# A change to a kernel

A Trainium2 kernel in Tile. Each change is traced through the code before it is run; then its result is given, and at the end why.

## The inputs

From the reference program:

~~~python
D_MODEL = 1024
BATCH = 1
SEQ = 256
DEPTH = 2
CHUNK = 64
D_POOL = D_MODEL // 4
POOL_WINDOWS = (2, 4, 8, 16)
N_POOL_GROUPS = len(POOL_WINDOWS)
POOL_GROUP = D_POOL // N_POOL_GROUPS
D_GMLP = 3 * D_MODEL // 8
GMLP_HEADS = 4
GMLP_HEAD_DIM = D_GMLP // GMLP_HEADS
GMLP_BLOCK = 128
D_CONV = D_MODEL - D_POOL - D_GMLP
CONV_WIDTH = 31
D_MIX = D_POOL + D_GMLP + D_CONV
D_IN = D_POOL + 2 * D_GMLP + 2 * D_CONV
D_FF = 2816
N_EXPERTS = 8
TOP_K = 2
D_FF_EXPERT = 3584
N_DENSE = (DEPTH + 1) // 2
N_MOE = DEPTH // 2
EPS = 1e-6
kernel_name = "hybrid_pool_gmlp_conv_moe_trunk"
_drawn_inputs = setup_inputs
def setup_inputs(seed: int = 0) -> dict:
    key = jax.random.key(seed)
    k = jax.random.split(key, 26)
    f32 = jnp.float32
    nrm = lambda kk, shape, s: jax.random.normal(kk, shape, f32) * s
    return {
        "x": nrm(k[0], (BATCH, SEQ, D_MODEL), 1.0),
        "norm1_g": 1.0 + nrm(k[1], (DEPTH, D_MODEL), 0.05),
        "w_in": nrm(k[2], (DEPTH, D_MODEL, D_IN), D_MODEL ** -0.5),
        "pool_w": nrm(k[3], (DEPTH, N_POOL_GROUPS, POOL_GROUP, POOL_GROUP), POOL_GROUP ** -0.5),
        "pool_scale": 1.0 + nrm(k[4], (DEPTH, D_POOL), 0.1),
        "gm_norm_g": 1.0 + nrm(k[5], (DEPTH, D_GMLP), 0.05),
        "gm_ws": nrm(k[6], (DEPTH, GMLP_HEADS, GMLP_BLOCK, GMLP_BLOCK), 0.5 * GMLP_BLOCK ** -0.5),
        "gm_b": 1.0 + nrm(k[7], (DEPTH, GMLP_HEADS, GMLP_BLOCK), 0.1),
        "conv_dw_w": nrm(k[8], (DEPTH, CONV_WIDTH, D_CONV), CONV_WIDTH ** -0.5),
        "conv_dw_b": nrm(k[9], (DEPTH, D_CONV), 0.02),
        "conv_ln_g": 1.0 + nrm(k[10], (DEPTH, D_CONV), 0.05),
        "conv_ln_b": nrm(k[11], (DEPTH, D_CONV), 0.02),
        "conv_pw_w": nrm(k[12], (DEPTH, D_CONV, D_CONV), D_CONV ** -0.5),
        "conv_pw_b": nrm(k[13], (DEPTH, D_CONV), 0.02),
        "w_out": nrm(k[14], (DEPTH, D_MIX, D_MODEL), D_MIX ** -0.5),
        "norm2_g": 1.0 + nrm(k[15], (DEPTH, D_MODEL), 0.05),
        "ffn_wg": nrm(k[16], (N_DENSE, D_MODEL, D_FF), D_MODEL ** -0.5),
        "ffn_wu": nrm(k[17], (N_DENSE, D_MODEL, D_FF), D_MODEL ** -0.5),
        "ffn_wd": nrm(k[18], (N_DENSE, D_FF, D_MODEL), D_FF ** -0.5),
        "moe_router": nrm(k[19], (N_MOE, D_MODEL, N_EXPERTS), D_MODEL ** -0.5),
        "moe_wg": nrm(k[20], (N_MOE, N_EXPERTS, D_MODEL, D_FF_EXPERT), D_MODEL ** -0.5),
        "moe_wu": nrm(k[21], (N_MOE, N_EXPERTS, D_MODEL, D_FF_EXPERT), D_MODEL ** -0.5),
        "moe_wd": nrm(k[22], (N_MOE, N_EXPERTS, D_FF_EXPERT, D_MODEL), D_FF_EXPERT ** -0.5),
        "final_g": 1.0 + nrm(k[23], (D_MODEL,), 0.05),
    }
def setup_inputs(seed=0):
    import zlib
    import numpy as np
    out = dict(_drawn_inputs(seed))
    spreads = {}
    factors = {}
    for name, (base, spread) in spreads.items():
        noise = np.random.default_rng([zlib.crc32(name.encode()), seed]).standard_normal(out[name].shape)
        drawn = base * np.exp(spread * noise) if base else spread * noise
        out[name] = __import__('jax').numpy.asarray(drawn.astype(out[name].dtype))
    for name, factor in factors.items():
        out[name] = (out[name] * factor).astype(out[name].dtype)
    return out
~~~

## The kernel

This version passes the check below. Parts that the changes do not touch are left out, as marked.

~~~python
from contextlib import ExitStack
import numpy as np
import concourse.bass as bass
import concourse.tile as tile
from concourse import mybir
from concourse._compat import with_exitstack
F32 = mybir.dt.float32
F32R = mybir.dt.float32r
I32 = mybir.dt.int32
AF = mybir.ActivationFunctionType
ALU = mybir.AluOpType
AX = mybir.AxisListType
P = 128
D = 1024
S = 256
NT = 2
DEPTH = 2
KD = D // P
DC = 384
NCT = DC // P
HEADS = 4
HD = DC // HEADS
CW = 31
DPOOL = 256
DFF = 2816
NFC = DFF // 256
E = 8
DFE = 3584
NEC = DFE // 512
EPS = 1e-6
QW = 1024
WINDOWS = (2, 4, 8, 16)
HALO = 16
GROUPS = (("c0", 256), ("c1", 256), ("c2", 256), ("a", DPOOL), ("v", DC), ("u", DC))
LOOKAHEAD = 4
RAW = 2048
NRAW = 14
POOLED = 'vvvppppppvppvvvvppvvpp'
ZQ = 3
NSIDE = 12
FILL = [(11, 0), (4, 0), (1, 0), (21, 0), (0, 0), (0, 0), (18, 7), (0, 13), (0, 3), (11, 13), (1, 0), (0, 0), (0, 0), (0, 0), (3, 0), (6, 0), (99, 99)]
PC_DW = 0
PC_DWB = PC_DW + NCT * CW
PC_LNG = PC_DWB + NCT
PC_LNB = PC_LNG + NCT
PC_PWB = PC_LNB + NCT
PC_PS = PC_PWB + NCT
PC_GMB = PC_PS + 2
PC_N = PC_GMB + HEADS
CC_ID = 0
CC_TRI = CC_ID + P
CC_IOTA = CC_TRI + P
CC_LT = CC_IOTA + P
CC_N = CC_LT + E * E
CM_F = 0
CM_H = CM_F + 4 * P
CM_P = CM_H + 4 * HALO
CM_N = CM_P + 4 * HALO
class Stream:
# ... lines 60 to 77 left out
    def loads(self, upto):
        while self.loaded < min(upto, len(self.pieces)):
            self.tiles[self.loaded] = self.load(self.pieces[self.loaded])
            self.loaded += 1
    def pump(self, ahead=LOOKAHEAD, pool=False):
        while self.cut < min(self.freed + ahead, len(self.units)):
            i, off, n, last, whole = self.units[self.cut]
            src = self.tiles[i][:, off:off + n]
            self.parts[self.cut] = src if whole else self.split(src, n, pool)
            self.cut += 1
            if last and not whole:
                self.loads(i + 1 + NRAW)
    def get(self):
        self.used += 1
        return self.parts.pop(self.used - 1)
    def done(self, pool=False):
        i, _, _, last, whole = self.units[self.freed]
        self.freed += 1
        if last and whole:
            self.loads(i + 1 + NRAW)
        self.pump(pool=pool)
@with_exitstack
def trunk_kernel(ctx, tc, x_in, w_in, w_out, ffn_gu, ffn_d, moe_g, moe_u, moe_d, router,
                 params, gains, gm_gain, gm_wsT, pool_w, conv_pw, consts, pool_m, out):
    nc = tc.nc
    PS = bass.MemoryType.PSUM
    con = ctx.enter_context(tc.tile_pool(name="con", bufs=1))
    raw = ctx.enter_context(tc.tile_pool(name="raw", bufs=NRAW))
    spl = ctx.enter_context(tc.tile_pool(name="spl", bufs=LOOKAHEAD))
    acc = ctx.enter_context(tc.tile_pool(name="acc", bufs=4, space=PS))
    gup = ctx.enter_context(tc.tile_pool(name="gup", bufs=2, space=PS))
    tpp = ctx.enter_context(tc.tile_pool(name="tpp", bufs=2, space=PS))
    wk = ctx.enter_context(tc.tile_pool(name="wk", bufs=2))
    hp = ctx.enter_context(tc.tile_pool(name="hp", bufs=1))
    ctx.enter_context(tc.manual_schedule())
    V, A, G, T = nc.vector, nc.scalar, nc.gpsimd, nc.tensor
    def load(src):
        w = raw.tile([P, RAW], F32, tag="raw", name="wraw")
        nc.sync.dma_start(out=w[:, :src.shape[1]], in_=src)
        return w
    def split(src, n, pool):
        hi = spl.tile([P, QW], F32R, tag="whi", name="whi")
        lo = spl.tile([P, QW], F32R, tag="wlo", name="wlo")
        A.activation(hi[:, :n], src, AF.Copy)
        (G if pool else V).tensor_tensor(out=lo[:, :n], in0=src, in1=hi[:, :n], op=ALU.subtract)
        return hi, lo
# ... lines 124 to 126 left out
        for _, width in GROUPS:
# ... lines 128 to 139 left out
    def expert_chunks(opening):
        ch = []
        last = E * NEC
        for i in range(last + 1):
            per = 1 if i >= last - 1 else 2
            if i < last:
                ch += [(w[i // NEC, i % NEC], [QW] * 4, bool(i) or w is moe_u or not opening, per) for w in (moe_g, moe_u)]
            if i:
                ch.append((moe_d[(i - 1) // NEC, (i - 1) % NEC], [QW] * 3 + [512] * 2 if i == last else [QW] * 4,
                           True, per))
        return ch
    W = Stream(load, split, chunks + expert_chunks(True))
    cst = con.tile([P, CC_N], F32, name="cst")
    A.dma_start(out=cst[:], in_=consts)
# ... lines 154 to 156 left out
    x = con.tile([P, NT, D], F32, name="x")
    def load_x(t):
        for hf in range(2):
            nc.sync.dma_start(out=x[:, t, hf * 512:(hf + 1) * 512],
                              in_=x_in[t * P:(t + 1) * P, hf * 512:(hf + 1) * 512])
    par = con.tile([P, DEPTH, PC_N], F32, name="par")
    mh = con.tile([P, 1], F32, name="mh")
    V.memset(mh[:], -0.5)
    one = con.tile([P, 1], F32, name="one")
    V.memset(one[:], 1.0)
    ones = one[:].broadcast_to([P, P])
    rt = con.tile([P, KD, E], F32, name="rt")
    sel = con.tile([P, NT, E], F32, name="sel")
    gate = con.tile([P, NT, E], F32, name="gate")
    pos = con.tile([P, NT, E], F32, name="pos")
    def split_x(ps, hi, lo):
        A.activation(hi, ps, AF.Copy)
        V.tensor_tensor(out=lo, in0=ps, in1=hi, op=ALU.subtract)
    def mm3(ps, xh, xl, wh, wl, start, stop):
        T.matmul(ps, xh, wh, start=start, stop=False)
        T.matmul(ps, xh, wl, start=False, stop=False)
        T.matmul(ps, xl, wh, start=False, stop=stop)
    def mm_halves(ps, xh, xl, w, k0, n):
        for kk in range(n):
            k = k0 + kk
            for hf in range(2):
                sl = slice(kk * 512 + hf * 256, kk * 512 + (hf + 1) * 256)
                o = ps[:, hf * 256:(hf + 1) * 256]
                T.matmul(o, xh[:, k, :], w[0][:, sl], start=(k == 0 and hf == 0), stop=False, skip_group_check=True)
                T.matmul(o, xh[:, k, :], w[1][:, sl], start=False, stop=False, skip_group_check=True)
                T.matmul(o, xl[:, k, :], w[0][:, sl], start=False, stop=(k == KD - 1), skip_group_check=True)
    def mm_unit(ps, xh, xl, w, k0, n, width, last=KD, started=False):
        for kk in range(n):
            sl = slice(kk * width, (kk + 1) * width)
            k = k0 + kk
            mm3(ps, xh[:, k, :], xl[:, k, :], w[0][:, sl], w[1][:, sl],
                k == 0 and not started, k == last - 1)
    def rsqrt(dst, src, scalar1, op0):
        V.tensor_scalar(out=dst, in0=src, scalar1=scalar1, scalar2=EPS, op0=op0, op1=ALU.add)
        G.tensor_tensor(out=dst, in0=dst, in1=mh[:], op=ALU.pow)
    def gain(i):
        g = wk.tile([P, D], F32, tag="gain", name="gain", bufs=2)
        nc.sync.dma_start(out=g[:], in_=gains[i:i + 1, :].broadcast_to([P, D]))
        return g
    def transposes(src, n):
        ps = tpp.tile([P, 4, P], F32, tag="tp", name="tps")
        for j in range(n):
            T.transpose(ps[:, j, :], src[:, j * P:(j + 1) * P], ident)
        return ps
    def rms_start(t, hold=None):
        hs = hold[0][t] if hold else [wk.tile([P, 512], F32, tag="h", name="h", bufs=3) for _ in range(2)]
        return hs, wk.tile([P, 2], F32, tag="ss", name="ss"), hold and hold[1]
    def rms_half(t, hf, state, add=None):
        hs, ss, g = state
        sl = slice(hf * 512, (hf + 1) * 512)
        xs = x[:, t, sl]
        if add is not None:
            V.tensor_tensor(out=xs, in0=add[:], in1=xs, op=ALU.add)
        if g:
            V.tensor_tensor(out=hs[hf][:], in0=xs, in1=g[:, sl], op=ALU.mult)
        A.activation(add[:] if g else hs[hf][:], xs, AF.Square, scale=1.0 / 32.0, accum_out=ss[:, hf:hf + 1])
    def rms_root(state):
        ss = state[1]
        rsqrt(ss[:, 0:1], ss[:, 0:1], ss[:, 1:2], ALU.add)
    def rms_end(t, g, state):
        hs, ss, left = state
        if left:
            return hs, ss
        for hf in range(2):
            sl = slice(hf * 512, (hf + 1) * 512)
            V.scalar_tensor_tensor(out=hs[hf][:], in0=x[:, t, sl], scalar=ss[:, 0:1], in1=g[:, sl],
                                   op0=ALU.mult, op1=ALU.mult)
        return hs
    def rms(t, g, add=None, hold=None):
        state = rms_start(t, hold)
        for hf in range(2):
            rms_half(t, hf, state, add and add[hf])
        rms_root(state)
        return rms_end(t, g, state)
    def across(name, t, shape=(KD, P), dtype=F32R):
        return hp.tile([P, *shape], dtype, tag="%s%d" % (name, t), name=name)
    def flipper():
        hh, hl = [None] * NT, [None] * NT
        def put(t, hs):
            hh[t], hl[t] = across("hh", t), across("hl", t)
            for q in range(2):
                ps = transposes(hs[q], 4)
                split_x(ps[:], hh[t][:, 4 * q:4 * q + 4, :], hl[t][:, 4 * q:4 * q + 4, :])
        return hh, hl, put
    def small_loads(l, mx, stage):
        if stage == 0:
            if l == 0:
                nc.sync.dma_start(out=par[:], in_=params)
            mx.gm_g = mx.pool.tile([P, DC], F32, name="gm_g")
            nc.sync.dma_start(out=mx.gm_g[:], in_=gm_gain[l:l + 1, :].broadcast_to([P, DC]))
            mx.wsT = mx.pool.tile([P, HEADS, P], F32, name="wsT")
            nc.sync.dma_start(out=mx.wsT[:], in_=gm_wsT[l])
        else:
            mx.cm = mx.pool.tile([P, CM_N], F32, name="cm")
            nc.sync.dma_start(out=mx.cm[:], in_=pool_m)
            mx.pbd = mx.pool.tile([P, 2, P], F32, name="pbd")
# ... lines 258 to 263 left out
    def mixing(l, mx, hh, hl, second):
        pool = mx.pool
        tmp = lambda name: wk.tile([P, 512], F32, tag="h", name=name, bufs=3)
        small = lambda name: pool.tile([P, S], F32, tag="th", name=name, bufs=3)
        cb = pool.tile([P, NCT, CW - 1 + S], F32, name="cb")
        mix_f = pool.tile([P, NT, 4, P], F32, name="mixf")
        banks = [gup.tile([P, 2, S], F32, tag="gu", name="ps_conv") for _ in range(2)]
        sums = [banks[c % 2][:, c // 2, :] for c in range(NCT)]
        part = pool.tile([P, S], F32, name="part")
        waiting, side = [], []
        plan = iter(FILL)
        def fill():
            n, m = next(plan)
            for f in side[:m]:
                f()
            del side[:m]
            while n and any(q for _, q in waiting):
                c, q = max(((c, q) for c, q in waiting if q), key=lambda w: (w[0] % 2 != fill.last, len(w[1])))
                fill.last = c % 2
                q.pop(0)()
                n -= 1
        fill.last = None
        turn = [0]
        def done():
            W.done(pool=POOLED[min(turn[0], len(POOLED) - 1)] == "p")
            turn[0] += 1
        def tap(c, k, n):
# ... lines 291 to 293 left out
            if k < n:
                if k == 0:
                    A.activation(part[:], i, AF.Identity, scale=wcol, bias=bias)
                else:
                    pt = pool.tile([P, S], F32, tag="pt", name="pt", bufs=3)
# ... lines 299 to 307 left out
        def conv(c, n=0):
            rest = [lambda k=k: tap(c, k, n) for k in range(n, CW)]
            side.extend(lambda k=k: tap(c, k, n) for k in range(n))
            if n:
                side.append(lambda: waiting.append((c, rest)))
            else:
                waiting.append((c, rest))
        def glu_a(ps):
            pv = ps[:].rearrange("p (t n) -> p t n", t=NT)
            th = small("th")
            tv = th[:].rearrange("p (t n) -> p t n", t=NT)
            A.activation(tv, pv[:, :, P:], AF.Tanh, scale=0.5)
            V.scalar_tensor_tensor(out=tv, in0=tv, scalar=1.0, in1=pv[:, :, :P], op0=ALU.add, op1=ALU.mult)
            return th
        def glu_b(c, th):
            ps = transposes(th, NT)
            A.activation(cb[:, c, CW - 1:], ps[:, :NT, :].rearrange("p t n -> p (t n)"), AF.Copy, scale=0.5)
        def narrow(ps, t):
            return ps[:, t * 256:(t + 1) * 256]
        G.memset(cb[:, :, :CW - 1], 0.0)
        pc = [acc.tile([P, 512], F32, tag="acc", name="ps_c") for _ in range(2)]
        us = [W.get() for _ in range(4)]
# ... lines 330 to 340 left out
        mx.pw = wk.tile([P, NCT, DC], F32, tag="gain", name="pw", bufs=2)
        nc.sync.dma_start(out=mx.pw[:], in_=conv_pw[l])
        ps = acc.tile([P, 512], F32, tag="acc", name="ps_c")
        us = [W.get() for _ in range(2)]
# ... lines 345 to 356 left out
        pa = acc.tile([P, 512], F32, tag="acc", name="ps_a")
        us = [W.get() for _ in range(2)]
# ... lines 359 to 369 left out
        pv = [acc.tile([P, 512], F32, tag="acc", name="ps_v") for _ in range(NT)]
# ... lines 371 to 385 left out
        for t in range(NT):
            v = tmp("vn")[:, :DC]
            ss = pool.tile([P, 1], F32, tag="ssv", name="ssv", bufs=2)
# ... lines 389 to 392 left out
        pu = [acc.tile([P, 512], F32, tag="acc", name="ps_u") for _ in range(NT)]
        pz = [None] * NT
        for q in range(4):
# ... lines 396 to 406 left out
            if q == ZQ:
                for t in range(NT):
                    pz[t] = acc.tile([P, 512], F32, tag="acc", name="ps_z")
# ... lines 410 to 421 left out
        po = [[acc.tile([P, 512], F32, tag="acc", name="ps_o") for _ in range(2)] for _ in range(NT)]
        def out_unit(q, hf):
            u = W.get()
            for t in range(NT):
                for kk in range(2):
                    T.matmul(po[t][hf][:], mix_f[:, t, 2 * q + kk, :], u[:, kk * 512:(kk + 1) * 512],
                             start=(q == 0 and kk == 0), stop=False)
            done()
# ... lines 430 to 447 left out
        us = [W.get() for _ in range(4)]
        def products(t, i):
            mm_unit(po[t][i // 2][:], mix[t][:, 0], mix[t][:, 1], us[i], 2 * (i % 2), 2, 512, started=True, last=4)
        return products, po
    def conv_a(t, cb):
        ps = tpp.tile([P, 4, P], F32, tag="tp", name="ps_ct")
        for c in range(NCT):
            T.transpose(ps[:, c, :], cb[:, c, CW - 1 + t * P:CW - 1 + (t + 1) * P], ident)
        return ps
    def conv_b(ps, mx, tmp):
        st = mx.pool.tile([P, 6], F32, tag="st", name="st", bufs=2)
        mv = mx.pool.tile([P, 2], F32, tag="mv", name="mv", bufs=2)
        pf = ps[:, :NCT, :].rearrange("p c s -> p (c s)")
        V.bn_stats(st[:], pf)
        V.bn_aggr(mv[:], st[:])
        V.tensor_scalar(out=mv[:, 1:2], in0=mv[:, 1:2], scalar1=EPS, scalar2=None, op0=ALU.add)
        G.tensor_tensor(out=mv[:, 1:2], in0=mv[:, 1:2], in1=mh[:], op=ALU.pow)
        xn = tmp("xn")[:, :DC]
        V.tensor_scalar(out=xn, in0=pf, scalar1=mv[:, 0:1], scalar2=mv[:, 1:2],
                        op0=ALU.subtract, op1=ALU.mult)
        return xn
    def conv_c(l, xn, tmp):
        ps = transposes(xn, NCT)
        sT = tmp("sT")[:, :DC]
        for c in range(NCT):
            A.activation(sT[:, c * P:(c + 1) * P], ps[:, c, :], AF.Silu,
                         scale=par[:, l, PC_LNG + c:PC_LNG + c + 1], bias=par[:, l, PC_LNB + c:PC_LNB + c + 1])
        return sT
    def conv_d(l, t, sT, pw, mix):
        ps = tpp.tile([P, 4, P], F32, tag="tp", name="pps")
        for d in range(NCT):
            for c in range(NCT):
                T.matmul(ps[:, d, :], pw[:, c, d * P:(d + 1) * P], sT[:, c * P:(c + 1) * P],
                         start=(c == 0), stop=(c == NCT - 1))
        for d in range(NCT):
            b = par[:, l, PC_PWB + d:PC_PWB + d + 1]
            A.activation(mix[:, 0, 1 + d, :], ps[:, d, :], AF.Identity, bias=b)
            V.scalar_tensor_tensor(out=mix[:, 1, 1 + d, :], in0=ps[:, d, :], scalar=b,
                                   in1=mix[:, 0, 1 + d, :], op0=ALU.add, op1=ALU.subtract)
    def pool_a(t, aS, cm, small):
        ps = tpp.tile([P, 512], F32, tag="tp", name="ps_m")
# ... lines 489 to 502 left out
    def pool_b(l, t, dT, pbd, mix_f):
        ps = tpp.tile([P, 512], F32, tag="tp", name="ps_b")
        for c in range(2):
            T.matmul(ps[:, c * P:(c + 1) * P], pbd[:, c, :], dT[:, c * P:(c + 1) * P], start=True, stop=True)
        for c in range(2):
            sc = par[:, l, PC_PS + c:PC_PS + c + 1]
            A.activation(mix_f[:, t, c, :], ps[:, c * P:(c + 1) * P], AF.Copy, scale=sc)
    def ffn(ff, hh, hl, second, g_next):
        y = []
        def swish(gu):
            s = ff.tile([P, 256], F32, tag="silu", name="silu", bufs=4)
            A.activation(s[:], gu[:, :256], AF.Silu)
            V.tensor_tensor(out=s[:], in0=s[:], in1=gu[:, 256:], op=ALU.mult)
            return s
        def flip_act(s):
            ah = ff.tile([P, 2, P], F32R, tag="ah", name="ah", bufs=4)
            al = ff.tile([P, 2, P], F32R, tag="al", name="al", bufs=4)
            ps = transposes(s, 2)
            split_x(ps[:, :2, :], ah[:], al[:])
            return ah, al
        def down(c, t, j, a, u):
            for hf in range(2):
                sl = slice(hf * 512, (hf + 1) * 512)
                mm3(y[t][hf][:], a[0][:, j, :], a[1][:, j, :], u[0][:, sl], u[1][:, sl],
                    c == 0 and j == 0, c == NFC - 1 and j == 1)
        act = None
        for c in range(NFC):
            if c:
                gu = [gup.tile([P, 512], F32, tag="gu", name="ps_gu") for _ in range(NT)]
            else:
                gu = [acc.tile([P, 512], F32, tag="acc", name="ps_gu0") for _ in range(NT)]
            held = c in (0, NFC - 1)
            us = []
            for q in range(4):
                us.append(W.get())
                for t in range(1 if held else NT):
                    if c == 0 and q == 3:
                        second()
                    mm_halves(gu[t], hh[t], hl[t], us[q], 2 * q, 2)
                if not held:
                    W.done()
                if c == 1 and q == 1:
                    act = [flip_act(s[t]) for t in range(NT)]
# ... lines 546 to 553 left out
            if c == 0:
                y += [[acc.tile([P, 512], F32, tag="acc", name="ffn_y") for _ in range(2)] for _ in range(NT)]
# ... lines 556 to 566 left out
        us = [W.get() for _ in range(4)]
        def products(t, i):
            if i == 2 and t == 0:
                last.append(flip_act(s[1]))
            down(NFC - 2 + i // 2, t, i % 2, (act if i < 2 else last)[t], us[i])
        return products, y
    def boundary(products, ps, g, put, early, hold=None):
        for i in range(4):
            products(0, i)
        hs0 = rms(0, g, ps[0], hold)
        state = None
        for i in range(4):
            if i == 3:
                put(0, hs0)
            products(1, i)
            if i < 2:
                W.done(pool=i == 1)
            if early and i == 2:
                state = rms_start(1, hold)
                rms_half(1, 0, state, ps[1][0])
        if not early:
            state = rms_start(1, hold)
            rms_half(1, 0, state, ps[1][0])
        rms_half(1, 1, state, ps[1][1])
        rms_root(state)
        W.done()
        hs1 = rms_end(1, g, state)
        W.done()
        return hs0, hs1
    lt = cst[:, CC_LT:CC_LT + E * E].rearrange("p (a b) -> p a b", a=E)
    def logits(t, hh, hl, rts):
        ps = acc.tile([P, 512], F32, tag="acc", name="ps_r")
        for k in range(KD):
            T.matmul(ps[:, :2 * E], hh[t][:, k, :], rts[:, k, :], start=(k == 0), stop=False)
            T.matmul(ps[:, :2 * E], hl[t][:, k, :], rts[:, k, :], start=False, stop=(k == KD - 1))
        return ps
    def choose(t, ps, ss, mo):
        L = mo.tile([P, E], F32, tag="L", name="L", bufs=2)
        A.activation(L[:], ps[:, E:2 * E], AF.Copy)
        V.tensor_tensor(out=L[:], in0=ps[:, :E], in1=L[:], op=ALU.add)
        V.tensor_scalar(out=L[:], in0=L[:], scalar1=ss, scalar2=None, op0=ALU.mult)
        La = L[:].unsqueeze(2).broadcast_to([P, E, E])
        Lb = L[:].unsqueeze(1).broadcast_to([P, E, E])
        gt = mo.tile([P, E, E], F32, tag="gt", name="gt")
        eq = mo.tile([P, E, E], F32, tag="eq", name="eq")
        V.tensor_tensor(out=eq[:], in0=Lb, in1=La, op=ALU.is_equal)
        V.tensor_tensor(out=gt[:], in0=Lb, in1=La, op=ALU.is_gt)
        V.tensor_tensor(out=eq[:], in0=eq[:], in1=lt, op=ALU.mult)
        V.tensor_tensor(out=gt[:], in0=gt[:], in1=eq[:], op=ALU.add)
        rank = mo.tile([P, E], F32, tag="rank", name="rank", bufs=2)
        V.tensor_reduce(out=rank[:], in_=gt[:], axis=AX.X, op=ALU.add)
        V.tensor_scalar(out=sel[:, t, :], in0=rank[:], scalar1=2.0, scalar2=None, op0=ALU.is_lt)
        return L
    def places(t):
        ps = acc.tile([P, 512], F32, tag="acc", name="ps_p")
        T.matmul(ps[:, :E], tri, sel[:, t, :], start=True, stop=(t == 0))
        if t:
            T.matmul(ps[:, :E], ones, sel[:, 0, :], start=False, stop=True)
        V.scalar_tensor_tensor(out=pos[:, t, :], in0=ps[:, :E], scalar=1.0, in1=sel[:, t, :],
                               op0=ALU.add, op1=ALU.mult)
    def weigh_a(t, L, mo):
        sv = mo.tile([P, E], F32, tag="sv", name="sv", bufs=2)
        vs = mo.tile([P, 1], F32, tag="vs", name="vs", bufs=2)
        V.tensor_tensor(out=sv[:], in0=sel[:, t, :], in1=L[:], op=ALU.mult)
        V.tensor_reduce(out=vs[:], in_=sv[:], axis=AX.X, op=ALU.add)
        V.tensor_scalar(out=vs[:], in0=vs[:], scalar1=-0.5, scalar2=None, op0=ALU.mult)
        return sv, vs
    def weigh_b(t, L, sv, vs):
        A.activation(sv[:], L[:], AF.Tanh, bias=vs[:])
    def weigh_c(t, sv):
        V.tensor_scalar(out=sv[:], in0=sv[:], scalar1=0.5, scalar2=0.5, op0=ALU.mult, op1=ALU.add)
        V.tensor_tensor(out=gate[:, t, :], in0=sv[:], in1=sel[:, t, :], op=ALU.mult)
    def overflow(mo):
        ps = tpp.tile([P, 512], F32, tag="tp", name="ps_n")
        for t in range(NT):
            T.matmul(ps[:, :E], ones, sel[:, t, :], start=(t == 0), stop=(t == NT - 1))
        most = mo.tile([P, 1], F32, name="most")
        V.tensor_reduce(out=most[:], in_=ps[:, :E], axis=AX.X, op=ALU.max)
        mosti = mo.tile([P, 1], I32, name="mosti")
        V.tensor_copy(mosti[:], most[:])
        return mosti
    def experts(mo, tok, W, gf, rest=None, opening=None):
        xe = {}
        def gather(e):
            Sg = wk.tile([P, NT, P], F32, tag="h", name="Sg", bufs=3)
            for t in range(NT):
                V.tensor_scalar(out=Sg[:, t, :], in0=iota1, scalar1=pos[:, t, e:e + 1],
                                scalar2=None, op0=ALU.is_equal)
            yield
            xs = across("hh", e % 2, dtype=F32)
            for q in range(2):
                ps = tpp.tile([P, 4, P], F32, tag="tp", name="ps_x")
                for kk in range(4):
                    k = 4 * q + kk
                    for t in range(NT):
                        T.matmul(ps[:, kk, :], tok[:, t, k * P:(k + 1) * P], Sg[:, t, :],
                                 start=(t == 0), stop=(t == NT - 1))
                (A.activation if q else V.tensor_copy)(xs[:, 4 * q:4 * q + 4, :], ps[:], *([AF.Copy] if q else []))
                yield
            ST = mo.tile([P, NT, P], F32R, tag="ST", name="ST", bufs=2)
            ps = tpp.tile([P, NT, P], F32, tag="tp", name="ps_s")
            for t in range(NT):
                T.transpose(ps[:, t, :], Sg[:, t, :], ident)
            A.activation(ST[:], ps[:], AF.Copy)
            xe[e] = (xs, None, ST, Sg)
            yield
        def down_half(c, j, hf, u, ah, y):
            sl = slice(hf * 512, (hf + 1) * 512)
            for r in range(0, P, 32):
                T.matmul(y[hf][r:r + 32, :], ah[:, j, r:r + 32], u[:, sl],
                         start=(c == 0 and j == 0), stop=(c == NEC - 1 and j == 3))
        def rows(ps, xs, w, k0, i):
            for kk in range(2):
                k = k0 + kk
                for n0, n in ((0, 512),) if i == 0 else ((0, 256), (256, 256)):
                    for r in (0, 64):
                        T.matmul(ps[r:r + 64, n0:n0 + n], xs[:, k, r:r + 64], w[:, kk * 512 + n0:kk * 512 + n0 + n],
                                 start=(k == 0 and n0 == 0), stop=(k == KD - 1), skip_group_check=True)
        def cut_y(y, hf):
            yh = wk.tile([P, 512], F32R, tag="h", name="yh", bufs=3)
            if hf:
                yl = mo.tile([P, 512], F32R, tag="yl", name="yl")
            else:
                yl = wk.tile([P, 512], F32R, tag="h", name="yl", bufs=3)
            split_x(y[hf][:], yh[:], yl[:])
            return yh, yl
        def combine(e, hf, yh, yl, after=None):
            ST = xe[e][2]
            for t in range(NT):
                ps = tpp.tile([P, 512], F32, tag="tp", name="ps_y")
                T.matmul(ps[:], ST[:, t, :], yh[:], start=True, stop=False)
                T.matmul(ps[:], ST[:, t, :], yl[:], start=False, stop=True)
                xs = x[:, t, hf * 512:(hf + 1) * 512]
                V.scalar_tensor_tensor(out=xs, in0=ps[:], scalar=gate[:, t, e:e + 1], in1=xs,
                                       op0=ALU.mult, op1=ALU.add)
                if after:
                    after(t, hf)
        pend = None
        late, flip = [], []
        opened = opening(gather(0)) if opening else list(gather(0))
        for e in range(E):
            coming = gather(e + 1) if e + 1 < E else iter(())
            for c in range(NEC):
                xs = xe[e][0]
                ps = []
                s = mo.tile([P, 512], F32, tag="silu2", name="silu2", bufs=1)
                for i in range(2):
                    ps.append(gup.tile([P, 512], F32, tag="gu", name="ps_gu"))
                    if opening and e + c + i == 0:
                        for t in range(NT):
                            T.matmul(ps[0][:], xe[0][3][:, t, :], opened[t][:], start=(t == 0), stop=(t == NT - 1))
                        A.activation(s[:], ps[0][:], AF.Copy)
                        continue
                    for q in range(4):
                        rows(ps[i], xs, W.get(), 2 * q, i)
                        W.done()
                        if i == 0 and q == 1 and flip:
                            flip.pop()()
                        if i == 0 and q in (1, 3) and late:
                            combine(*late.pop(0))
                    if i == 0:
                        A.activation(s[:], ps[0][:], AF.Silu)
                V.tensor_tensor(out=s[:], in0=s[:], in1=ps[1][:], op=ALU.mult)
                steps = [None] * 4
                if pend:
                    def step(j, pend=pend):
                        _, pc, ah, y = pend
                        u = W.get()
                        for hf in range(2):
                            down_half(pc, j, hf, u, ah, y)
                        W.done()
                    steps = [lambda j=j: step(j) for j in range(4)]
                if pend:
                    for f in steps:
                        f()
                    if pend[1] == NEC - 1:
                        late = [(pend[0], hf) + cut_y(pend[3], hf) for hf in range(2)]
                if c > 1:
                    next(coming, None)
                if c == 0:
                    y = [acc.tile([P, 512], F32, tag="acc", name="ps_ye") for _ in range(2)]
                ah = mo.tile([P, 4, P], F32, tag="eah", name="eah")
                def turn(s=s, ah=ah):
                    tp = transposes(s, 4)
                    A.activation(ah[:, :2, :], tp[:, :2, :], AF.Copy)
                    V.tensor_copy(ah[:, 2:, :], tp[:, 2:, :])
# ... lines 753 to 756 left out
                if rest and c > 1:
                    next(rest, None)
                pend = (e, c, ah, y)
        cut = []
        for j in range(4):
            for hf in range(2):
                if j == 3 or hf == 0:
                    u, at = W.get(), 0
                for r in range(0, P, 32):
                    T.matmul(y[hf][r:r + 32, :], ah[:, j, r:r + 32], u[:, at:at + 512], start=False, stop=(j == 3))
                at = 512
                if j == 3 or hf:
                    W.done()
                if j == 3:
                    cut.append(cut_y(y, hf))
        tags = ("silu2", "eah")
        spare = [None, [mo.tile([P, 512], F32, tag=tag, name="hx") for tag in tags]], None
        states = [rms_start(0), rms_start(1, spare)]
        for hf in range(2):
            combine(E - 1, hf, *cut[hf], after=lambda t, hf: rms_half(t, hf, states[t]))
        for t in range(NT):
            rms_root(states[t])
            for hf, h in enumerate(rms_end(t, gf, states[t])):
                nc.sync.dma_start(out=out[t * P:(t + 1) * P, hf * 512:(hf + 1) * 512], in_=h[:])
# ... lines 781 to 785 left out
    mix_ctx = tc.tile_pool(name="mx0", bufs=1)
# ... lines 787 to 793 left out
    hh, hl, put = flipper()
    hs0 = rms(0, g)
    W.pump(1, pool=True)
# ... lines 797 to 799 left out
    for hf in range(2):
# ... lines 801 to 805 left out
    gf = gain(DEPTH)
    products, ps = mixing(0, mx, hh, hl, lambda: put(1, hs1))
    hh, hl, put = flipper()
    hs0, hs1 = boundary(products, ps, gf, put, True)
    mix_ctx.__exit__(None, None, None)
    with tc.tile_pool(name="ff", bufs=2) as ff:
        g = gain(1)
        products, ps = ffn(ff, hh, hl, lambda: put(1, hs1), g)
        nc.sync.dma_start(out=rt[:], in_=router)
        hh, hl, put = flipper()
        hs0, hs1 = boundary(products, ps, g, put, False)
    mix_ctx = tc.tile_pool(name="mx1", bufs=1)
# ... lines 818 to 821 left out
    gf = gain(DEPTH + 1)
    products, ps = mixing(1, mx, hh, hl, lambda: put(1, hs1))
    mix_ctx.__exit__(None, None, None)
    mo = ctx.enter_context(tc.tile_pool(name="mo", bufs=1))
    tok = mo.tile([P, NT, D], F32, name="tok")
    hold = [[tok[:, t, hf * 512:(hf + 1) * 512] for hf in range(2)] for t in range(NT)], gf
    rts = mo.tile([P, KD, 2 * E], F32R, name="rts")
    split_x(rt[:], rts[:, :, :E], rts[:, :, E:])
    Ls, most = [None] * NT, []
    hh, hl, put = flipper()
    (hs0, ss0), (hs1, ss1) = boundary(products, ps, gf, lambda t, hs: put(t, hs[0]), True, hold=hold)
    gf = gain(2 * DEPTH)
    def opening(coming):
        hs, ss = (hs0, hs1), (ss0[:, 0:1], ss1[:, 0:1])
        def route(t):
            Ls[t] = choose(t, logits(t, hh, hl, rts), ss[t], mo)
        def scale(t):
            for h in hs[t]:
                A.activation(h[:], h[:], AF.Copy, scale=ss[t])
        between = {(0, 0): (put, 1, hs1), (0, 1): (scale, 0), (0, 2): (route, 0), (0, 3): (route, 1),
                   (1, 0): (scale, 1), (1, 1): (places, 0), (1, 2): (places, 1), (1, 3): (next, coming)}
        us = [W.get() for _ in range(4)]
        s = []
        for t in range(NT):
            ps = gup.tile([P, 512], F32, tag="gu", name="ps_gu0")
# ... lines 847 to 853 left out
            s.append(wk.tile([P, 512], F32, tag="h", name="s", bufs=3))
# ... lines 855 to 857 left out
    def rest():
        most.append(overflow(mo))
        yield
        sv = [weigh_a(t, Ls[t], mo) for t in range(NT)]
        yield
        for t in range(NT):
            weigh_b(t, Ls[t], *sv[t])
        yield
        for t in range(NT):
            weigh_c(t, sv[t][0])
        yield
    experts(mo, tok, W, gf, rest(), opening)
    over = nc.values_load(most[0][0:1, 0:1], min_val=0, max_val=S)
    with tc.If(over > P):
        V.tensor_scalar(out=pos[:], in0=pos[:], scalar1=-float(P), scalar2=None, op0=ALU.add)
        W2 = Stream(load, split, expert_chunks(False))
# ... lines 874 to 876 left out
def _kxn(w, kt):
    k, n = w.shape
    return w.reshape(kt, P, n).transpose(1, 0, 2)
def _blocks(w):
    *outer, p, n = w.shape
    return np.moveaxis(w.reshape(*outer, p, n // RAW, RAW), -2, -3)
def _consts():
    c = np.zeros((P, CC_N), np.float32)
    i = np.arange(P)
    c[:, CC_ID:CC_ID + P] = np.eye(P)
    c[:, CC_TRI:CC_TRI + P] = i[:, None] < i[None, :]
    c[:, CC_IOTA:CC_IOTA + P] = i[None, :] + 1
    a = np.arange(E)
    c[:, CC_LT:CC_LT + E * E] = (a[None, :] < a[:, None]).reshape(-1)
    return c
def _pool_matrices():
    c = np.zeros((P, CM_N), np.float32)
    i = np.arange(P)
    d = i[None, :] - i[:, None]
    for g, w in enumerate(WINDOWS):
        inside = (d >= 0) & (d < w)
        c[:, CM_F + g * P:CM_F + (g + 1) * P] = inside / np.float32(w) - (d == 0)
        c[:, CM_H + g * HALO:CM_H + (g + 1) * HALO] = (
            inside / np.minimum(i[None, :] + 1, w).astype(np.float32) - (d == 0))[:, :HALO]
        dp = d[:, :HALO] + P
        c[:, CM_P + g * HALO:CM_P + (g + 1) * HALO] = ((dp >= 0) & (dp < w)) / np.float32(w)
    return c
# ... lines 904 to 942 left out
def kernel(**inputs):
# ... lines 944 to 947 left out
    for name, a in _layout(inputs).items():
        arrays[f"in_{name}_dram"] = a
        args.append(nc.dram_tensor(f"in_{name}_dram", a.shape, mybir.dt.from_np(a.dtype), kind="ExternalInput").ap())
    args.append(nc.dram_tensor("out_0_dram", (S, D), F32, kind="ExternalOutput").ap())
# ... lines 952 to 956 left out
~~~

## The check

Each version is built for the chip and then run in the instruction-level simulator with its race detector on. The run must end, and the outputs must be finite and agree with the reference within bounds. A version can fail by a data race, a semaphore race, a deadlock, NaN or inf, wrong values, a read of memory that it has not written, or a refusal by the build. The simulator fills memory that was never written with NaN and refuses most reads of bytes that still belong to an earlier tile. Tile gives a tile its slot at its first write; tiles of one tag take their slots in the order in which the code first writes them, while other ready work may be reordered; a deadlock over slots is found when the kernel is built.

## Change 1, to the kernel above

~~~diff
--- before.py
+++ after.py
@@ -5,12 +5,14 @@
 from concourse import mybir
 from concourse._compat import with_exitstack
 F32 = mybir.dt.float32
+BF16 = mybir.dt.bfloat16
 F32R = mybir.dt.float32r
 I32 = mybir.dt.int32
 AF = mybir.ActivationFunctionType
 ALU = mybir.AluOpType
 AX = mybir.AxisListType
 P = 128
+HALF = 64
 D = 1024
 S = 256
 NT = 2
@@ -143,7 +145,8 @@
         for i in range(last + 1):
             per = 1 if i >= last - 1 else 2
             if i < last:
-                ch += [(w[i // NEC, i % NEC], [QW] * 4, bool(i) or w is moe_u or not opening, per) for w in (moe_g, moe_u)]
+                ch += [(w[i // NEC, i % NEC], [QW] * 4, bool(i) or w is moe_u or not opening, per)
+                       for w in (moe_g, moe_u)]
             if i:
                 ch.append((moe_d[(i - 1) // NEC, (i - 1) % NEC], [QW] * 3 + [512] * 2 if i == last else [QW] * 4,
                            True, per))
@@ -176,15 +179,6 @@
         T.matmul(ps, xh, wh, start=start, stop=False)
         T.matmul(ps, xh, wl, start=False, stop=False)
         T.matmul(ps, xl, wh, start=False, stop=stop)
-    def mm_halves(ps, xh, xl, w, k0, n):
-        for kk in range(n):
-            k = k0 + kk
-            for hf in range(2):
-                sl = slice(kk * 512 + hf * 256, kk * 512 + (hf + 1) * 256)
-                o = ps[:, hf * 256:(hf + 1) * 256]
-                T.matmul(o, xh[:, k, :], w[0][:, sl], start=(k == 0 and hf == 0), stop=False, skip_group_check=True)
-                T.matmul(o, xh[:, k, :], w[1][:, sl], start=False, stop=False, skip_group_check=True)
-                T.matmul(o, xl[:, k, :], w[0][:, sl], start=False, stop=(k == KD - 1), skip_group_check=True)
     def mm_unit(ps, xh, xl, w, k0, n, width, last=KD, started=False):
         for kk in range(n):
             sl = slice(kk * width, (kk + 1) * width)
@@ -538,7 +532,7 @@
                 for t in range(1 if held else NT):
                     if c == 0 and q == 3:
                         second()
-                    mm_halves(gu[t], hh[t], hl[t], us[q], 2 * q, 2)
+                    mm_unit(gu[t][:], hh[t], hl[t], us[q], 2 * q, 2, 512)
                 if not held:
                     W.done()
                 if c == 1 and q == 1:
@@ -636,17 +630,22 @@
     def weigh_c(t, sv):
         V.tensor_scalar(out=sv[:], in0=sv[:], scalar1=0.5, scalar2=0.5, op0=ALU.mult, op1=ALU.add)
         V.tensor_tensor(out=gate[:, t, :], in0=sv[:], in1=sel[:, t, :], op=ALU.mult)
-    def overflow(mo):
-        ps = tpp.tile([P, 512], F32, tag="tp", name="ps_n")
+    def count(mo):
+        ps = acc.tile([P, 512], F32, tag="acc", name="ps_n")
         for t in range(NT):
             T.matmul(ps[:, :E], ones, sel[:, t, :], start=(t == 0), stop=(t == NT - 1))
+        many = mo.tile([P, E], I32, name="many")
+        V.tensor_scalar(out=many[:], in0=ps[:, :E], scalar1=HALF + 0.5, scalar2=None, op0=ALU.is_gt)
         most = mo.tile([P, 1], F32, name="most")
         V.tensor_reduce(out=most[:], in_=ps[:, :E], axis=AX.X, op=ALU.max)
         mosti = mo.tile([P, 1], I32, name="mosti")
         V.tensor_copy(mosti[:], most[:])
-        return mosti
-    def experts(mo, tok, W, gf, rest=None, opening=None):
-        xe = {}
+        return many, mosti
+    def experts(mo, tok, W, gf, rest=None, opening=None, many=None):
+        xe, index = {}, {}
+        nil = mo.tile([P, HALF], BF16, name="nil")
+        V.memset(nil[:], 0.0)
+        nil2 = nil[:, 0:1].broadcast_to([P, 512])
         def gather(e):
             Sg = wk.tile([P, NT, P], F32, tag="h", name="Sg", bufs=3)
             for t in range(NT):
@@ -661,41 +660,61 @@
                     for t in range(NT):
                         T.matmul(ps[:, kk, :], tok[:, t, k * P:(k + 1) * P], Sg[:, t, :],
                                  start=(t == 0), stop=(t == NT - 1))
-                (A.activation if q else V.tensor_copy)(xs[:, 4 * q:4 * q + 4, :], ps[:], *([AF.Copy] if q else []))
+                if q:
+                    A.activation(xs[:, 4:, :], ps[:], AF.Copy)
+                else:
+                    V.tensor_copy(xs[:, :4, :], ps[:])
                 yield
-            ST = mo.tile([P, NT, P], F32R, tag="ST", name="ST", bufs=2)
+            ST = mo.tile([P, NT, P], F32, tag="ST", name="ST", bufs=2)
             ps = tpp.tile([P, NT, P], F32, tag="tp", name="ps_s")
             for t in range(NT):
                 T.transpose(ps[:, t, :], Sg[:, t, :], ident)
             A.activation(ST[:], ps[:], AF.Copy)
-            xe[e] = (xs, None, ST, Sg)
+            xe[e] = (xs, ST, Sg)
             yield
-        def down_half(c, j, hf, u, ah, y):
-            sl = slice(hf * 512, (hf + 1) * 512)
-            for r in range(0, P, 32):
-                T.matmul(y[hf][r:r + 32, :], ah[:, j, r:r + 32], u[:, sl],
-                         start=(c == 0 and j == 0), stop=(c == NEC - 1 and j == 3))
-        def rows(ps, xs, w, k0, i):
-            for kk in range(2):
-                k = k0 + kk
-                for n0, n in ((0, 512),) if i == 0 else ((0, 256), (256, 256)):
-                    for r in (0, 64):
-                        T.matmul(ps[r:r + 64, n0:n0 + n], xs[:, k, r:r + 64], w[:, kk * 512 + n0:kk * 512 + n0 + n],
-                                 start=(k == 0 and n0 == 0), stop=(k == KD - 1), skip_group_check=True)
+        def where(e, few, more):
+            if many is None:
+                more()
+                return
+            if e not in index:
+                index[e] = T.value_load(many[0][0:1, e:e + 1], min_val=0, max_val=1)
+            for arm in tc.Switch({mybir.EngineType.PE: index[e]}, 2):
+                (more if arm else few)()
+        def zeros(ps):
+            pair(ps, nil[:, :HALF], nil2, 1, False, True)
+        def pair(ps, left, right, half, start, stop):
+            for r in range(2):
+                T.matmul(ps[HALF * r:HALF * (r + 1), 256 * half:256 * (half + 1)], left, right[:, 256 * r:256 * (r + 1)],
+                         start=start and not half, stop=stop, skip_group_check=True)
+        def up(e, ps, us):
+            xs = xe[e][0]
+            def part(half):
+                for k in range(KD):
+                    pair(ps, xs[:, k, HALF * half:HALF * (half + 1)], us[k // 2][:, k % 2 * 512:(k % 2 + 1) * 512], half,
+                         k == 0, k == KD - 1)
+            part(0)
+            where(e, lambda: zeros(ps), lambda: part(1))
+        def down(c, ah, y, us, half, js, hfs):
+            for j in js:
+                for hf in hfs:
+                    left = ah[:, 2 * half + j % 2, HALF * (j // 2):HALF * (j // 2 + 1)]
+                    pair(y[hf], left, us[j][:, hf * 512:(hf + 1) * 512], half, c == 0 and j == 0, c == NEC - 1 and j == 3)
         def cut_y(y, hf):
-            yh = wk.tile([P, 512], F32R, tag="h", name="yh", bufs=3)
-            if hf:
-                yl = mo.tile([P, 512], F32R, tag="yl", name="yl")
-            else:
-                yl = wk.tile([P, 512], F32R, tag="h", name="yl", bufs=3)
-            split_x(y[hf][:], yh[:], yl[:])
-            return yh, yl
-        def combine(e, hf, yh, yl, after=None):
-            ST = xe[e][2]
+            ys = wk.tile([P, 512], F32, tag="h", name="ys", bufs=3)
+            for half in range(2):
+                for r in range(2):
+                    o = ys[HALF * half:HALF * (half + 1), 256 * r:256 * (r + 1)]
+                    i = y[hf][HALF * r:HALF * (r + 1), 256 * half:256 * (half + 1)]
+                    if r:
+                        A.activation(o, i, AF.Copy)
+                    else:
+                        V.tensor_copy(o, i)
+            return ys
+        def combine(e, hf, ys, after=None):
+            ST = xe[e][1]
             for t in range(NT):
                 ps = tpp.tile([P, 512], F32, tag="tp", name="ps_y")
-                T.matmul(ps[:], ST[:, t, :], yh[:], start=True, stop=False)
-                T.matmul(ps[:], ST[:, t, :], yl[:], start=False, stop=True)
+                T.matmul(ps[:], ST[:, t, :], ys[:], start=True, stop=True)
                 xs = x[:, t, hf * 512:(hf + 1) * 512]
                 V.scalar_tensor_tensor(out=xs, in0=ps[:], scalar=gate[:, t, e:e + 1], in1=xs,
                                        op0=ALU.mult, op1=ALU.add)
@@ -707,45 +726,43 @@
         for e in range(E):
             coming = gather(e + 1) if e + 1 < E else iter(())
             for c in range(NEC):
-                xs = xe[e][0]
                 ps = []
                 s = mo.tile([P, 512], F32, tag="silu2", name="silu2", bufs=1)
                 for i in range(2):
                     ps.append(gup.tile([P, 512], F32, tag="gu", name="ps_gu"))
                     if opening and e + c + i == 0:
-                        for t in range(NT):
-                            T.matmul(ps[0][:], xe[0][3][:, t, :], opened[t][:], start=(t == 0), stop=(t == NT - 1))
+                        for half in range(2):
+                            for t in range(NT):
+                                pair(ps[0], xe[0][2][:, t, HALF * half:HALF * (half + 1)], opened[t], half,
+                                     t == 0, t == NT - 1)
                         A.activation(s[:], ps[0][:], AF.Copy)
                         continue
+                    us = [W.get() for _ in range(4)]
+                    up(e, ps[i], us)
                     for q in range(4):
-                        rows(ps[i], xs, W.get(), 2 * q, i)
                         W.done()
-                        if i == 0 and q == 1 and flip:
-                            flip.pop()()
-                        if i == 0 and q in (1, 3) and late:
+                    if i == 0 and flip:
+                        flip.pop()()
+                    if i == 0:
+                        while late:
                             combine(*late.pop(0))
-                    if i == 0:
                         A.activation(s[:], ps[0][:], AF.Silu)
                 V.tensor_tensor(out=s[:], in0=s[:], in1=ps[1][:], op=ALU.mult)
-                steps = [None] * 4
                 if pend:
-                    def step(j, pend=pend):
-                        _, pc, ah, y = pend
-                        u = W.get()
-                        for hf in range(2):
-                            down_half(pc, j, hf, u, ah, y)
+                    pe, pc, ah, py = pend
+                    us = [W.get() for _ in range(4)]
+                    down(pc, ah, py, us, 0, range(4), range(2))
+                    where(pe, lambda: [zeros(py[hf]) for hf in range(2) if pc == 0],
+                          lambda: down(pc, ah, py, us, 1, range(4), range(2)))
+                    for q in range(4):
                         W.done()
-                    steps = [lambda j=j: step(j) for j in range(4)]
-                if pend:
-                    for f in steps:
-                        f()
-                    if pend[1] == NEC - 1:
-                        late = [(pend[0], hf) + cut_y(pend[3], hf) for hf in range(2)]
+                    if pc == NEC - 1:
+                        late = [(pe, hf, cut_y(py, hf)) for hf in range(2)]
                 if c > 1:
                     next(coming, None)
                 if c == 0:
                     y = [acc.tile([P, 512], F32, tag="acc", name="ps_ye") for _ in range(2)]
-                ah = mo.tile([P, 4, P], F32, tag="eah", name="eah")
+                ah = mo.tile([P, 4, P], F32, tag="eah", name="eah", bufs=2)
                 def turn(s=s, ah=ah):
                     tp = transposes(s, 4)
                     A.activation(ah[:, :2, :], tp[:, :2, :], AF.Copy)
@@ -758,22 +775,27 @@
                     next(rest, None)
                 pend = (e, c, ah, y)
         cut = []
-        for j in range(4):
-            for hf in range(2):
-                if j == 3 or hf == 0:
-                    u, at = W.get(), 0
-                for r in range(0, P, 32):
-                    T.matmul(y[hf][r:r + 32, :], ah[:, j, r:r + 32], u[:, at:at + 512], start=False, stop=(j == 3))
-                at = 512
-                if j == 3 or hf:
-                    W.done()
-                if j == 3:
-                    cut.append(cut_y(y, hf))
-        tags = ("silu2", "eah")
-        spare = [None, [mo.tile([P, 512], F32, tag=tag, name="hx") for tag in tags]], None
+        W.pump(5)
+        us = [W.get() for _ in range(3)]
+        down(NEC - 1, ah, y, us, 0, range(3), range(2))
+        for hf in range(2):
+            w3 = W.get()
+            us = us[:3] + [w3 if hf == 0 else None]
+            full = lambda j: us[j][:, hf * 512:(hf + 1) * 512] if j < 3 else w3
+            def part(half, js):
+                for j in js:
+                    left = ah[:, 2 * half + j % 2, HALF * (j // 2):HALF * (j // 2 + 1)]
+                    pair(y[hf], left, full(j), half, False, j == 3)
+            part(0, [3])
+            where(E - 1, lambda: None, lambda: part(1, range(4)))
+            cut.append(cut_y(y, hf))
+        for _ in range(5):
+            W.done()
+        tags = (("silu2", 1), ("eah", 2))
+        spare = [None, [mo.tile([P, 512], F32, tag=tag, name="hx", bufs=n) for tag, n in tags]], None
         states = [rms_start(0), rms_start(1, spare)]
         for hf in range(2):
-            combine(E - 1, hf, *cut[hf], after=lambda t, hf: rms_half(t, hf, states[t]))
+            combine(E - 1, hf, cut[hf], after=lambda t, hf: rms_half(t, hf, states[t]))
         for t in range(NT):
             rms_root(states[t])
             for hf, h in enumerate(rms_end(t, gf, states[t])):
@@ -827,7 +849,7 @@
     hold = [[tok[:, t, hf * 512:(hf + 1) * 512] for hf in range(2)] for t in range(NT)], gf
     rts = mo.tile([P, KD, 2 * E], F32R, name="rts")
     split_x(rt[:], rts[:, :, :E], rts[:, :, E:])
-    Ls, most = [None] * NT, []
+    Ls, counts = [None] * NT, []
     hh, hl, put = flipper()
     (hs0, ss0), (hs1, ss1) = boundary(products, ps, gf, lambda t, hs: put(t, hs[0]), True, hold=hold)
     gf = gain(2 * DEPTH)
@@ -838,8 +860,11 @@
         def scale(t):
             for h in hs[t]:
                 A.activation(h[:], h[:], AF.Copy, scale=ss[t])
+        def counted(coming):
+            next(coming)
+            counts.extend(count(mo))
         between = {(0, 0): (put, 1, hs1), (0, 1): (scale, 0), (0, 2): (route, 0), (0, 3): (route, 1),
-                   (1, 0): (scale, 1), (1, 1): (places, 0), (1, 2): (places, 1), (1, 3): (next, coming)}
+                   (1, 0): (scale, 1), (1, 1): (places, 0), (1, 2): (places, 1), (1, 3): (counted, coming)}
         us = [W.get() for _ in range(4)]
         s = []
         for t in range(NT):
@@ -856,8 +881,6 @@
         list(coming)
         return s
     def rest():
-        most.append(overflow(mo))
-        yield
         sv = [weigh_a(t, Ls[t], mo) for t in range(NT)]
         yield
         for t in range(NT):
@@ -866,8 +889,8 @@
         for t in range(NT):
             weigh_c(t, sv[t][0])
         yield
-    experts(mo, tok, W, gf, rest(), opening)
-    over = nc.values_load(most[0][0:1, 0:1], min_val=0, max_val=S)
+    experts(mo, tok, W, gf, rest(), opening, counts)
+    over = nc.values_load(counts[1][0:1, 0:1], min_val=0, max_val=S)
     with tc.If(over > P):
         V.tensor_scalar(out=pos[:], in0=pos[:], scalar1=-float(P), scalar2=None, op0=ALU.add)
         W2 = Stream(load, split, expert_chunks(False))
~~~

### Trace

1. The hunks in order.
   - Constants: `BF16` and `HALF = 64`. `expert_chunks`: a line wrap only.
   - `mm_halves` removed; its printed call in `ffn` becomes `mm_unit(gu[t][:], ..., 2 * q, 2, 512)` (tags `gu`, `acc`).
   - `overflow` becomes `count`: bank tag `acc`, new I32 tile `many`.
   - `experts`: new `nil`; `ST` to F32; `rows` and `down_half` replaced by `where`, `zeros`, `pair`, `up`, `down`; `cut_y` yields one F32 tile `ys` (tag `h`); `combine` runs one matmul.
   - Main loop: four units fetched at once, flips and late combines after them, `eah` with two slots.
   - Tail: `W.pump(5)`, second half under `where`, five `done`, `hx` with matching slot counts.
   - `opening`/`rest`: `counted` at (1, 3), `rest` one step shorter, `over` from `counts[1]`.

2. `mm_unit` in `ffn`. At q=0, k=0, `mm3` starts over 512 fp32 columns, one 2 KiB bank; at q=3, kk=1, k=7 it stops. Slices are 0:512 and 512:1024 of the 1024-wide unit, the same weights as the two 256 halves. Does another caller of `mm_halves` remain? The held token tile's lines are left out, as are parts of `opening`; no printed line calls it.

3. `pair` layout. `up` writes `ps[64r+i, 256*half+n]` = token 64*half+i, feature 256r+n. With r=1, half=1: partitions 64:128, columns 256:512, left `xs[:, k, 64:128]`, right columns 256:512 of the 512-wide k slice. The unit for k=7 is `us[3][:, 512:1024]`. Stationary width 64 gives 64 output partitions starting at 0 or 64, both legal column-tile positions.

4. Do the two halves of a bank clear one another's sums? `start=start and not half`: at k=0, half 0, r=0 clears the bits of the bank in quadrants 0-1, and r=1 clears quadrants 2-3. The Trainium skill (PSUM) says `first_mm` clears the bank's bits over the written quadrants, and a matmul without it overwrites where clear and adds where set. Half 1 never starts, so k=0 overwrites columns 256:512 and k=1..7 add. `zeros` meets clear bits and overwrites with zero. The columns are disjoint; half 0's clears all come before half 1's first write, since TensorE matmuls land in order.

5. The opened chunk, e=c=i=0: half 0 with t=0 starts, t=1 adds; half 1 with t=0 overwrites, t=1 adds. Both halves get written, so `ps[0]` is full before the Copy. For an expert with at most 64 tokens, positions run 1..64, so `Sg` columns 64..127 are zero and half 1 is zero.

6. Transposition. Block b of `s` is columns 128b; `tp[f, 2*half+jj, 64r+i]` is token 64*half+i, feature 256r+128jj+f. `down` for feature chunk j reads `ah[:, 2*half + j%2, 64*(j//2):...]`; j=3, half=1 gives block 3, columns 64:128, which is feature 384+f. Each index agrees.

7. `down` over an expert. At pc=0, j=0, half 0 starts both `y[hf]`. The many arm then overwrites half 1 at j=0 and adds after; the few arm writes zeros once, at pc=0, and nothing for pc=1..6. Is half 1 ever read unwritten in the few arm? `cut_y` comes after pc=6, long after those zeros; for the last expert, pc=0 is handled at c=1, before the tail's `where(E - 1, lambda: None, ...)`.

8. `cut_y`: `ys[64*half.., 256r..]` takes `y[hf][64r.., 256*half..]`, restoring token rows and model columns. VectorE and ScalarE take r=0 and r=1, disjoint quadrants, and Tile orders same-bank pairs in any case. Four copies fill all 128 by 512 of `ys`. Start partitions are 0 and 64, and one PSUM input per instruction is legal. `combine` is F32 on F32, no less exact than the F32R pair.

9. The branch index. `count` reduces `sel`, written at (0, 2) and (0, 3), before `counted` at (1, 3). `many` is 1 where the count exceeds 64.5, so 64 stays few and 65 goes to many. `T.value_load` reads `many[0][0:1, e:e+1]`, written by VectorE under that name earlier; `counts.extend` runs inside `opening`, before the loop. `many=None` for the second pass takes `more()`; that call is on left-out lines.

10. Synchronisation across arms. Both arms issue only TensorE work. Half 0 reads the same weights just before each full Switch, so those arrivals are met outside it; `nil` is another producer, from one earlier memset, and half 1's blocks of `ah`, `ah[:, 2:, :]`, come from a VectorE copy that half 0 does not read. A raw slot's last read may sit in the many arm alone; Tile generates releases and semaphores over the Switch. Whether an empty arm is accepted is builder behaviour, for which no printed line shows a refusal.

11. Streams. After earlier `done` calls freed equals used, and `cut = freed + 4` gives four `get`. The tail has five units, 1024 three times and 512 twice; `W.pump(5)` cuts all five. `full(3)` is `w3`, 512 wide, so `right[:, 256:512]` fits. For j<3 the `hf*512` slice fits 1024. Pieces were loaded up to fourteen ahead, so five have their tiles. `us[:3]` survives the rebind, and `part` runs at once with its own `hf` and `w3`.

12. Slots, `silu2` with one: the old `s` is last read by `turn`; `flip.pop()()` comes before `A.activation(s, ps[0], Silu)`, the new tile's first write, so no cycle forms. `eah` with two: the flip writes chunk c-1's `ah` before `down` reads it.

13. Tag `h`, three slots: Sg plus two opened tiles at the start; later two `ys` written at c=0 and consumed at c=1, while `Sg` comes at c=2. In the tail, ys0, ys1 and the first `hs` fill three; the second `hs` is first written after combine(hf=1, t=0), when ys0's readers precede it. `spare` supplies tile 1. Tag `acc`: `ps_n` follows released routing banks, and two `ps_ye` come after the old pair's `cut_y`.

14. Order of the gate: `rest` runs `weigh_a`, `weigh_b`, `weigh_c` at c=2, 3, 4 of e=0; the first `combine` is at e=1, c=1, so `gate` is written. Removed `yl` (2 KiB) pays for the extra `eah` slot (2 KiB); `nil` and `many` add 160 bytes, with padding still small.

15. The riskiest new access is half 1 of each bank that `up` or `down` fills, written only within a branch; `start=start and not half` with `zeros` in the few arm closes it. The printed lines show no fault in layout, bits, slots or stream counts. Remaining doubt lies in the Switch inside the builder and in the left-out lines near `ffn` and `opening`. The forecast is that the version passes.

Verdict before the run: it passes the check (chance of passing: 76 in 100).

### Result

The version passed the check.

## Why change 1 passed

A near version read memory that it had not written, or went out of bounds:

~~~text
RuntimeError: Attempt to read data for psum tensor ps_gu_3504 (id: 138) accessed memory that's potentially conflicting with
  - ps_gu0_3419 (line 867, id: 130)
~~~

From that version to this one:

~~~diff
--- before.py
+++ after.py
@@ -6,4 +6,5 @@
 from concourse._compat import with_exitstack
 F32 = mybir.dt.float32
+BF16 = mybir.dt.bfloat16
 F32R = mybir.dt.float32r
 I32 = mybir.dt.int32
@@ -643,4 +644,7 @@
     def experts(mo, tok, W, gf, rest=None, opening=None, many=None):
         xe, index = {}, {}
+        nil = mo.tile([P, HALF], BF16, name="nil")
+        V.memset(nil[:], 0.0)
+        nil2 = nil[:, 0:1].broadcast_to([P, 512])
         def gather(e):
             Sg = wk.tile([P, NT, P], F32, tag="h", name="Sg", bufs=3)
@@ -677,6 +681,6 @@
             for arm in tc.Switch({mybir.EngineType.PE: index[e]}, 2):
                 (more if arm else few)()
-        def nothing():
-            pass
+        def zeros(ps):
+            pair(ps, nil[:, :HALF], nil2, 1, False, True)
         def pair(ps, left, right, half, start, stop):
             for r in range(2):
@@ -690,5 +694,5 @@
                          k == 0, k == KD - 1)
             part(0)
-            where(e, nothing, lambda: part(1))
+            where(e, lambda: zeros(ps), lambda: part(1))
         def down(c, ah, y, us, half, js, hfs):
             for j in js:
@@ -711,6 +715,5 @@
             for t in range(NT):
                 ps = tpp.tile([P, 512], F32, tag="tp", name="ps_y")
-                where(e, lambda: T.matmul(ps[:], ST[:HALF, t, :], ys[:HALF, :], start=True, stop=True),
-                      lambda: T.matmul(ps[:], ST[:, t, :], ys[:], start=True, stop=True))
+                T.matmul(ps[:], ST[:, t, :], ys[:], start=True, stop=True)
                 xs = x[:, t, hf * 512:(hf + 1) * 512]
                 V.scalar_tensor_tensor(out=xs, in0=ps[:], scalar=gate[:, t, e:e + 1], in1=xs,
@@ -750,5 +753,6 @@
                     us = [W.get() for _ in range(4)]
                     down(pc, ah, py, us, 0, range(4), range(2))
-                    where(pe, nothing, lambda: down(pc, ah, py, us, 1, range(4), range(2)))
+                    where(pe, lambda: [zeros(py[hf]) for hf in range(2) if pc == 0],
+                          lambda: down(pc, ah, py, us, 1, range(4), range(2)))
                     for q in range(4):
                         W.done()
@@ -784,5 +788,5 @@
                     pair(y[hf], left, full(j), half, False, j == 3)
             part(0, [3])
-            where(E - 1, nothing, lambda: part(1, range(4)))
+            where(E - 1, lambda: None, lambda: part(1, range(4)))
             cut.append(cut_y(y, hf))
         for _ in range(5):
~~~

The weak spot is the right-hand column half of each bank. `up` always runs `part(0)`, which writes columns 0:256; columns 256:512 are written only inside `where`. Afterwards `A.activation(s[:], ps[0][:], AF.Silu)` and the multiply with `ps[1][:]` read all 512 columns, whichever arm ran.

This version's few arm is `lambda: zeros(ps)`, and `zeros` calls `pair(ps, nil[:, :HALF], nil2, 1, False, True)`: both 64-partition blocks, columns 256:512. `start` is false. The Trainium skill's PSUM page says a matmul without `first_mm` overwrites where the bit is clear, and half 0's start cleared the bank's bits on those quadrants. So exact zeros are left there.

The near version had `where(e, nothing, lambda: part(1))`. With the few arm taken, half the bank still held an earlier tile. Its message says so: a read of `ps_gu_3504` met bytes of `ps_gu0_3419`, the `gu` tile that `opening` had used. The rule, from the message and the check's statement, is that the simulator refuses most reads of bytes that still belong to an earlier tile.

For `y`, the few arm at `pc == 0` writes the zeros once, and `cut_y` reads them after the last chunk. The full-height `combine` also relies on those rows of `ys` being finite.

On a chip. No chip run of this version is shown, and a pass in the simulator leaves that open.

The trace in hindsight. The forecast was right. Step 4 decided it: `zeros` writes columns 256:512 over bits that half 0's start had cleared; step 7 does the same for `y`, and step 15 names this access as the riskiest.

Step 13 holds: `late` is filled at c=0, once the pending chunk is `NEC - 1`, and combined in the i=0 pass of c=1, while the next `Sg` comes at c=2; expert 0's `Sg` and `opened` come before the loop, as that step's opening words say. The printed lines show no step of the trace to be false.

The pass settles the doubt in step 10 over the Switch and the empty tail arm for the build and simulator. Steps 2 and 9 touched left-out lines and said so.

To carry over. To check, when a matmul over part of a PSUM tile moves into a branch while a later instruction reads the whole tile: that on every path the remaining columns have been written before that read, and that the accumulate bits there make the first matmul write to them an overwrite.
